# Two-layer mixer: attention, state-space scan and gated-delta recurrence in parallel

A Trainium2 kernel in Tile, and a series of changes to it. Each change is traced through the code, then its result is given.

For each of two layers the kernel normalises 18 tiles of 128 tokens, splits them into float32r high and low parts in `hi` and `lo`, and projects them in three groups of six tiles. `prep` fills 256 of the 768 columns of `hi` and `lo` per call, and the projection results go to SBUF tiles such as `gates` and `v1` and to DRAM tiles such as `zn_d`, `zt_d` and `qt_d`. Attention units, the state-space scan and the gated-delta recurrence follow, taking PSUM from `ps_s`, `ps_o` and `ps_g`, and write the mixed features to `mx_d`. An output projection multiplies them by `w_out`, applies a gate and adds the residual. Dependencies between instructions on tiles are tracked by the framework, which places every semaphore wait and lets a tile's slot be reused only after its last access.

## The inputs

The reference program's inputs, by name, type and shape:

~~~text
x: float32 [1, 2048, 1024]
c: float32 [1, 1024]
ctx: float32 [1, 256, 1024]
c_ctx: float32 [1024]
norm_w: float32 [2, 1024]
w_mod: float32 [2, 1024, 3072]
b_mod: float32 [2, 3072]
w_in: float32 [2, 1024, 3100]
conv_w: float32 [2, 3, 1408]
conv_b: float32 [2, 1408]
ssd_A_log: float32 [2, 2, 6]
ssd_dt_bias: float32 [2, 2, 6]
ssd_D: float32 [2, 6]
ssd_norm_w: float32 [2, 384]
gdn_A_log: float32 [2, 2, 4]
gdn_dt_bias: float32 [2, 2, 4]
gdn_norm_w: float32 [2, 64]
q_norm_w: float32 [2, 64]
k_norm_w: float32 [2, 64]
w_out: float32 [2, 1024, 1024]
~~~

## The kernel

This version passes the check below. Parts that the changes do not touch are left out, as marked.

~~~python
import itertools
from contextlib import ExitStack
import numpy as np
import concourse.bass as bass
import concourse.tile as tile
from concourse import mybir
from concourse._compat import with_exitstack
F32 = mybir.dt.float32
F32R = mybir.dt.float32r
AF = mybir.ActivationFunctionType
ALU = mybir.AluOpType
AX = mybir.AxisListType
PSUM = bass.MemoryType.PSUM
DRAM = bass.MemoryType.DRAM
P = 128
D = 1024
KD = D // P
LC, LX = 256, 2048
NTOK = LC + LX
NT = NTOK // P
TC = LC // P
DEPTH = 2
EPS = 1e-6
CONV = 1408
NM = CONV // P
PROJ = 3100
# ... lines 27 to 29 left out
HS, HG, HQ, HK = 6, 4, 6, 2
GRP = [(0, 6), (6, 6), (12, 6)]
GT = 768
def rev(t):
    return TC - 1 - t if t < TC else NT + TC - 1 - t
# ... lines 35 to 55 left out
C_OFF, C_ARR = _consts()
def _rope():
    f = (np.float32(10000.0) ** (-np.arange(16, dtype=np.float32) / np.float32(16))).astype(np.float32)
    t = np.arange(LX)
    ang = np.stack([(t // 64).astype(np.float32)[:, None] * f, (t % 64).astype(np.float32)[:, None] * f], axis=1)
    c = np.cos(ang.astype(np.float64)).astype(np.float32)
    s = np.sin(ang.astype(np.float64)).astype(np.float32)
    ce = np.stack([c, c], axis=2).reshape(LX, 64)
    se = np.stack([-s, s], axis=2).reshape(LX, 64)
    return np.ascontiguousarray(np.concatenate([ce, se], axis=1))
R_ARR = _rope()
E_ARR = np.ascontiguousarray(np.broadcast_to(np.eye(32, dtype=np.float32).reshape(1, 1024), (P, 1024)))
@with_exitstack
def hybrid_kernel(ctx, tc, x, c, ctx_in, c_ctx, norm_w, w_mod, b_mod, w_in, conv_w, conv_b, ssd_A_log,
# ... lines 70 to 75 left out
    const = ctx.enter_context(tc.tile_pool(reuse_waits="tile", name="const", bufs=1))
    lay = ctx.enter_context(tc.tile_pool(reuse_waits="tile", name="lay", bufs=2))
    dram = ctx.enter_context(tc.tile_pool(name="dram", bufs=1, space=DRAM))
    cst = const.tile([P, C_ARR.shape[1]], F32, name="cst")
    nc.sync.dma_start(cst, cst_in)
    def cc(n):
        o, w = C_OFF[n]
        return cst[:, o:o + w]
    ident = cc("ident")
    identr = const.tile([P, P], F32R, name="identr")
    nc.vector.tensor_copy(identr, ident)
    mhalf = const.tile([P, 32], F32, name="mhalf")
    nc.gpsimd.memset(mhalf, -0.5)
    def rsqrt(out_ap, in_ap, n):
        nc.gpsimd.tensor_tensor(out=out_ap, in0=in_ap, in1=mhalf[:, :n], op=ALU.pow)
    sc = const.tile([P, KD, 2], F32, name="sc")
    with tc.tile_pool(reuse_waits="tile", name="ini", bufs=1) as ini:
        cl = ini.tile([P, 2, KD], F32, name="cl")
        nc.sync.dma_start(cl[:, 0, :], c.rearrange("o (p k) -> p (o k)", p=P))
        nc.sync.dma_start(cl[:, 1, :], c_ctx.rearrange("(p k) -> p k", p=P))
        th = ini.tile([P, 2, KD], F32, name="th")
# ... lines 97 to 99 left out
    xr_d = dram.tile([NTOK, D], F32, name="xr_d")
    cv_d = dram.tile([CONV, NTOK], F32, name="cv_d")
    zn_d = dram.tile([NT, P, 640], F32, name="zn_d")
    zt_d = dram.tile([384, NTOK], F32, name="zt_d")
    qt_d = dram.tile([P, HQ, NTOK], F32, name="qt_d")
    pre_d = dram.tile([NT, P, 3, 4, 64], F32, name="pre_d")
    cd_d = dram.tile([NT, 4, 32, 4, 32], F32, name="cd_d")
    xd_d = dram.tile([2, NT, 4, 32, 2, 4, 32], F32, name="xd_d")
    gt_d = dram.tile([DEPTH, P, 2, D], F32, name="gt_d")
    kt_d = dram.tile([256, NTOK], F32, name="kt_d")
    sm_d = dram.tile([4, 2, 512], F32, name="sm_d")
    unit_no = itertools.count()
    xn_d = dram.tile([NT, P, 384], F32, name="xn_d")
    mx_d = dram.tile([D, NTOK], F32, name="mx_d")
    def src_tile(l, t):
        if l > 0:
            return xr_d[t * P:(t + 1) * P, :]
        if t < TC:
            return ctx_in[0, t * P:(t + 1) * P, :]
        return x[0, (t - TC) * P:(t - TC + 1) * P, :]
    def layer_vectors(l, ps=None):
        lv = lay.tile([P, 80], F32, name="lv")
        mod = lay.tile([P, 16, 2], F32, name="mod")
        rowv = lay.tile([P, 46], F32, name="rowv")
        qkw = lay.tile([P, 8, 64], F32, name="qkw", bufs=1)
        with ExitStack() as vx:
            vp = vx.enter_context(tc.tile_pool(reuse_waits="tile", name="vec", bufs=1, side="right"))
            if ps is None:
                pool = vx.enter_context(tc.tile_pool(reuse_waits="tile", name="vps0", bufs=1, space=PSUM))
                ps = lambda name: pool.tile([P, 512], F32, name=name)
            rows = vp.tile([80, P], F32, name="rows")
# ... lines 131 to 150 left out
    def modulation(l, L, ps=None, parts=(0, 1)):
# ... lines 152 to 154 left out
        with ExitStack() as vx:
            if ps is None:
                pool = vx.enter_context(tc.tile_pool(reuse_waits="tile", name="vps1", bufs=2, space=PSUM))
                ps = lambda name: pool.tile([P, 512], F32, name=name)
            wmp = vx.enter_context(tc.tile_pool(reuse_waits="tile", name="wm", bufs=2, side="right"))
            for nb in range(12):
                if (0 if nb < 8 else 1) not in parts:
                    continue
                wt = wmp.tile([P, KD, 256], F32, name="wmt")
# ... lines 164 to 175 left out
                else:
                    bg = wmp.tile([P, 256], F32, name="bg")
                    nc.scalar.dma_start(bg, b_mod[l:l + 1, nb * 256:(nb + 1) * 256].to_broadcast([P, 256]))
                    for j in range(1 if last else 2):
# ... lines 180 to 183 left out
                        go = wmp.tile([P, 256], F32, name="go")
                        nc.vector.tensor_tensor(out=go, in0=pg, in1=bg, op=ALU.add)
                        nc.sync.dma_start(gt_d[l, :, j, (nb - 8) * 256:(nb - 7) * 256], go)
    for l in range(DEPTH):
        last = l == DEPTH - 1
        if l == 0:
            L = layer_vectors(0)
# ... lines 191 to 193 left out
        kv = kvx.enter_context(tc.tile_pool(reuse_waits="tile", name="kv", bufs=1))
        khh = kv.tile([P, HK, NTOK], F32R, name="khh")
        klo = kv.tile([65, HK, NTOK], F32R, name="klo")
        v1 = kv.tile([P, NT, 192], F32, name="v1")
        gates = lay.tile([P, NT, 28], F32, name="gates", bufs=1)
# ... lines 199 to 201 left out
        with ExitStack() as ax:
            hp = ax.enter_context(tc.tile_pool(reuse_waits="tile", name="hp", bufs=1))
            wp = ax.enter_context(tc.tile_pool(reuse_waits="tile", name="wp", bufs=2))
            xp = ax.enter_context(tc.tile_pool(reuse_waits="tile", name="xp", bufs=2))
            cp = ax.enter_context(tc.tile_pool(reuse_waits="tile", name="cp", bufs=2))
            npool = ax.enter_context(tc.tile_pool(reuse_waits="tile", name="np", bufs=2))
            pmm = ax.enter_context(tc.tile_pool(reuse_waits="tile", name="pmm", bufs=5, space=PSUM))
            ptr = ax.enter_context(tc.tile_pool(reuse_waits="tile", name="ptr", bufs=3, space=PSUM))
            halo = hp.tile([P, NM, 2], F32, name="halo")
            hi = hp.tile([P, KD, GT], F32R, name="hi")
            lo = hp.tile([P, KD, GT], F32R, name="lo")
# ... lines 213 to 217 left out
            def qk_tile(t, ps, h0, nh):
                W = nh * 64
                sq = npool.tile([P, 5, 64], F32, name="qsq", tag="qsq", bufs=1)
                nc.scalar.activation(out=sq[:, :nh, :].rearrange("p h d -> p (h d)"), in_=ps[:, :W], func=AF.Square)
                ss = npool.tile([P, 2, 5], F32, name="qss")
                nc.vector.tensor_reduce(ss[:, 0, :nh], sq[:, :nh, :], axis=AX.X, op=ALU.add)
                nc.vector.tensor_scalar(out=ss[:, 0, :nh], in0=ss[:, 0, :nh], scalar1=1.0 / 64, scalar2=EPS,
                                        op0=ALU.mult, op1=ALU.add)
                rsqrt(ss[:, 1, :nh], ss[:, 0, :nh], nh)
                xq = npool.tile([P, 5, 64], F32, name="xq")
                nc.vector.tensor_tensor(out=xq[:, :nh, :], in0=ps[:, :W].rearrange("p (h d) -> p h d", d=64),
                                        in1=ss[:, 1, :nh, None].to_broadcast([P, nh, 64]), op=ALU.mult)
                nc.gpsimd.tensor_tensor(out=xq[:, :nh, :], in0=xq[:, :nh, :], in1=qkw[:, h0:h0 + nh, :], op=ALU.mult)
                if t >= TC:
                    rp = npool.tile([P, 2, 64], F32, name="rp")
                    nc.scalar.dma_start(rp, rope_in[(t - TC) * P:(t - TC + 1) * P, :].rearrange("p (a d) -> p a d", a=2))
                    rb = npool.tile([P, 5, 64], F32, name="rb", bufs=1)
                    xv = xq[:, :nh, :].rearrange("p h (a s f) -> p h a s f", a=2, s=2)
                    rv = rb[:, :nh, :].rearrange("p h (a s f) -> p h a s f", a=2, s=2)
                    sv = rp[:, 1, :].rearrange("p (a s f) -> p a s f", a=2, s=2)
                    for s in range(2):
                        nc.vector.tensor_tensor(out=rv[:, :, :, s, :], in0=xv[:, :, :, 1 - s, :],
                                                in1=sv[:, None, :, s, :].to_broadcast([P, nh, 2, 16]), op=ALU.mult)
                    nc.gpsimd.tensor_tensor(out=xq[:, :nh, :], in0=xq[:, :nh, :],
                                            in1=rp[:, 0:1, :].to_broadcast([P, nh, 64]), op=ALU.mult)
                    nc.vector.tensor_tensor(out=xq[:, :nh, :], in0=xq[:, :nh, :], in1=rb[:, :nh, :], op=ALU.add)
                nq = min(nh, HQ - h0)
                hl = npool.tile([P, 5, 2, 64], F32R, name="hl")
                nc.scalar.copy(out=hl[:, :nq, 0, :], in_=xq[:, :nq, :])
                nc.vector.tensor_tensor(out=hl[:, :nq, 1, :], in0=xq[:, :nq, :], in1=hl[:, :nq, 0, :].bitcast(F32), op=ALU.subtract)
                if nh > nq:
                    nc.scalar.copy(out=hl[:, 1:3, :, :], in_=xq[:, 1:3, None, :].to_broadcast([P, 2, 2, 64]))
                    nc.vector.tensor_tensor(out=hl[:, 3:5, :, :], in0=xq[:, 1:3, None, :].to_broadcast([P, 2, 2, 64]),
                                            in1=hl[:, 1:3, :, :].bitcast(F32), op=ALU.subtract)
                qo = npool.tile([P, 5, P], F32R, name="qo", bufs=1)
                ts = slice(t * P, (t + 1) * P)
                for a, b in ((0, 3), (3, 5)):
                    pt = ptr.tile([P, 4, P], F32R, name="ptq", tag="pt")
                    for i in range(a, b):
                        nc.tensor.transpose(pt[:, i - a, :], hl[:, i, :, :].rearrange("p a d -> p (a d)"), identr)
                    pf = pt.bitcast(F32)
                    if nh == nq:
                        nc.scalar.copy(out=qo[:, a:b, :], in_=pf[:, 0:b - a, :])
                    elif a == 0:
                        nc.scalar.copy(out=qo[:, 0:1, :], in_=pf[:, 0:1, :])
                        nc.scalar.copy(out=khh[:, :, ts], in_=pf[:, 1:3, :])
                    else:
                        nc.scalar.copy(out=klo[0:64, :, ts], in_=pf[0:64, 0:2, :])
                nc.sync.dma_start(qt_d[:, h0:h0 + nq, ts], qo[:, :nq, :].bitcast(F32))
            def prep(t0, tb):
                j = 1 if t0 + tb < TC else 0
                xs = []
                for u in range(2):
                    t = t0 + tb + u
                    xt = xp.tile([P, D], F32, name="xt")
                    nc.sync.dma_start(xt, src_tile(l, t))
                    sq = xp.tile([P, D], mybir.dt.bfloat16, name="sq", bufs=1)
                    ss = xp.tile([P, 2], F32, name="ss", bufs=4)
                    nc.scalar.activation(out=sq, in_=xt, func=AF.Square, accum_out=ss[:, 0:1])
                    nc.vector.tensor_scalar(out=ss[:, 0:1], in0=ss[:, 0:1], scalar1=1.0 / D, scalar2=EPS,
                                            op0=ALU.mult, op1=ALU.add)
                    rsqrt(ss[:, 1:2], ss[:, 0:1], 1)
                    nc.vector.tensor_scalar(out=xt, in0=xt, scalar1=ss[:, 1:2], scalar2=None, op0=ALU.mult)
                    xs.append(xt)
                sl = slice(tb * P, tb * P + 256)
                for k2 in range(KD // 2):
                    pt = ptr.tile([P, 2, 256], F32, name="pt")
                    for kq in range(2):
                        k = 2 * k2 + kq
                        for u in range(2):
                            nc.tensor.transpose(pt[:, kq, u * P:(u + 1) * P], xs[u][:, k * P:(k + 1) * P], ident)
                    ht = xp.tile([P, 2, 256], F32, name="ht")
                    for kq in range(2):
                        k = 2 * k2 + kq
                        nc.scalar.activation(out=ht[:, kq, :], in_=pt[:, kq, :], func=AF.Identity,
                                             bias=mod[:, k, j:j + 1], scale=mod[:, 8 + k, j:j + 1])
                    ks = slice(2 * k2, 2 * k2 + 2)
                    nc.vector.tensor_copy(hi[:, ks, sl], ht)
                    nc.vector.tensor_tensor(out=lo[:, ks, sl], in0=ht, in1=hi[:, ks, sl].bitcast(F32), op=ALU.subtract)
            prep(0, 0)
            prep(0, 2)
            prep(0, 4)
            for g, (t0, ntl) in enumerate(GRP):
                for bi, (kind, c0, w, arg) in enumerate(blocks):
                    wh = wp.tile([P, KD, w], F32R, name="wh", tag="wh")
                    wl = wp.tile([P, KD, w], F32R, name="wl", tag="wl")
                    for kh in range(2):
                        ks = slice(4 * kh, 4 * kh + 4)
                        wt = wp.tile([P, 4, w], F32, name="wt", tag="wt")
                        nc.sync.dma_start(wt, w_l[:, ks, c0:c0 + w])
                        nc.scalar.copy(out=wh[:, ks, :], in_=wt)
                        nc.vector.tensor_tensor(out=wl[:, ks, :], in0=wt, in1=wh[:, ks, :].bitcast(F32), op=ALU.subtract)
                    if kind == "n":
                        for u in range(ntl):
                            t = t0 + u
                            if bi == len(blocks) - 1 and g < 2 and u in (2, 4):
                                prep(GRP[g + 1][0], u - 2)
                            if last and t < TC and arg in (0, 2):
                                continue
                            ps = pmm.tile([P, w], F32, name="ps", tag="ps")
# ... lines 318 to 323 left out
                            if arg < 2:
                                zw = 334 if arg == 0 else 50
                                zn = npool.tile([P, 334], F32, name="zn", tag="zn")
                                if arg == 0:
                                    nc.scalar.activation(out=zn, in_=ps, func=AF.Tanh, scale=0.5)
                                    nc.vector.scalar_tensor_tensor(out=zn, in0=zn, scalar=1.0, in1=ps, op0=ALU.add, op1=ALU.mult)
                                    nc.sync.dma_start(zn_d[t, :, 0:334], zn)
                                else:
# ... lines 332 to 337 left out
                                    if last and t < TC:
                                        continue
# ... lines 340 to 344 left out
                            else:
                                if arg == 2:
                                    qk_tile(t, ps, 0, 5)
                                else:
# ... lines 349 to 351 left out
                        if bi == len(blocks) - 1 and g < 2:
                            prep(GRP[g + 1][0], 4)
                    else:
                        for m in range(w // P):
                            ch = c0 // P + m
                            if kind == "t":
                                W = GT + 3
                                raw = cp.tile([P, W], F32, name="raw")
# ... lines 360 to 367 left out
                            for sb, (s0, sn) in enumerate(((0, 256), (256, 512)) if g == 0 else ((0, 384), (384, 384))):
                                if last and g == 0 and sb == 0 and (kind == "z" or ch in (4, 5, 6)):
                                    if kind == "t":
                                        nc.gpsimd.memset(raw[:, 1:257], 0.0)
                                    continue
                                ps = pmm.tile([P, sn], F32, name="ps", tag="ps")
                                n = 0
# ... lines 375 to 379 left out
                                if kind == "z":
                                    z = cp.tile([P, 512], F32, name="z", tag="z", bufs=1)
                                    nc.scalar.activation(out=z[:, :sn], in_=ps, func=AF.Tanh, scale=0.5)
                                    nc.vector.scalar_tensor_tensor(out=z[:, :sn], in0=z[:, :sn], scalar=1.0, in1=ps,
                                                                   op0=ALU.add, op1=ALU.mult)
                                    nc.sync.dma_start(zt_d[(arg + m) * P:(arg + m + 1) * P,
                                                           t0 * P + s0:t0 * P + s0 + sn], z[:, :sn])
                                else:
                                    d0 = s0 + 2 if g else s0 + 1 + sb
                                    nc.scalar.copy(out=raw[:, d0:d0 + sn], in_=ps)
                            if kind == "t":
                                nc.gpsimd.tensor_copy(halo[:, ch, :], raw[:, 768:770])
                                n0 = GT if g < 2 else GT + 1
                                acc = cp.tile([P, GT + 1], F32, name="acc", tag="acc", bufs=1)
                                th = cp.tile([P, GT + 1], F32, name="th", bufs=1)
# ... lines 395 to 407 left out
                                else:
                                    b0 = t0 * P - 1
                                    nc.sync.dma_start(cv_d[r0, b0:b0 + n0], th[:, :n0])
        if l == dbg_layer and "cv" in dbg:
            nc.sync.dma_start(dbg["cv"], cv_d); nc.sync.dma_start(dbg["zn"], zn_d); nc.sync.dma_start(dbg["zt"], zt_d)
            nc.sync.dma_start(dbg["qt"], qt_d); nc.sync.dma_start(dbg["gates"], gates)
            nc.sync.dma_start(dbg["khh"], khh.bitcast(F32)); nc.sync.dma_start(dbg["klo"], klo.bitcast(F32)); nc.sync.dma_start(dbg["v1"], v1)
        if stop == "A" and l == dbg_layer:
            kvx.close()
            return
        with ExitStack() as bx:
            ap_ = bx.enter_context(tc.tile_pool(reuse_waits="tile", name="ap", bufs=2))
            ps_s = bx.enter_context(tc.tile_pool(reuse_waits="tile", name="ps_s", bufs=3, space=PSUM))
            ps_o = bx.enter_context(tc.tile_pool(reuse_waits="tile", name="ps_o", bufs=1, space=PSUM))
            ps_g = bx.enter_context(tc.tile_pool(reuse_waits="tile", name="ps_g", bufs=4, space=PSUM))
            def slot(name):
                return ps_g.tile([P, 512], F32, name=name, tag="g")
            def unit_max(h, q0, qn, k0t, k1t, st):
                kvh = h // 3
                ob = 0 if kvh == 0 else 64
                q2 = ap_.tile([P, 512], F32R, name="q2")
                nc.sync.dma_start(q2[:, :qn].bitcast(F32), qt_d[:, h, q0:q0 + qn])
                zs = ap_.tile([P, 512], F32, name="zs")
                nc.sync.dma_start(zs[ob:ob + 64, :qn], zt_d[h * 64:(h + 1) * 64, q0:q0 + qn])
                qm = ap_.tile([65, 512], F32R, name="qm")
                nc.gpsimd.tensor_copy(qm[0:64, :qn], q2[0:64, :qn].bitcast(F32))
                st.update(q2=q2, zs=zs, qm=qm)
                kn = (k1t - k0t) * P
                pieces = [(a, min(512, kn - a)) for a in range(0, kn, 512)]
                nm = ap_.tile([P, 4], F32, name="nm")
                for u in range(qn // P):
                    mx = ap_.tile([P, 8], F32, name="mx", bufs=4)
                    for i, (a, n) in enumerate(pieces):
                        pq = ps_s.tile([P, 512], F32, name="pq", tag="s")
                        nc.tensor.matmul(pq[:, :n], q2[:, u * P:(u + 1) * P], khh[:, kvh, k0t * P + a:k0t * P + a + n],
                                         start=True, stop=True)
                        nc.vector.tensor_reduce(mx[:, i:i + 1], pq[:, :n], axis=AX.X, op=ALU.max)
                        yield
                    nc.vector.tensor_reduce(nm[:, u:u + 1], mx[:, 0:len(pieces)], axis=AX.X, op=ALU.max)
                nc.vector.tensor_scalar(out=nm[:, :qn // P], in0=nm[:, :qn // P], scalar1=-1.0, scalar2=None, op0=ALU.mult)
                pm = ps_s.tile([P, 512], F32, name="pm", tag="s")
                for u in range(qn // P):
                    nc.tensor.matmul(pm[64:65, u * P:(u + 1) * P], nm[:, u:u + 1], ident, start=True, stop=True)
                nc.vector.tensor_copy(qm[64:65, :qn], pm[64:65, :qn])
                yield
            def unit_main(h, q0, qn, k0t, k1t, st):
# ... lines 454 to 456 left out
                po = ps_o.tile([P, 512], F32, name="po")
                pend = []
                def pv():
                    kt, pe = pend.pop(0)
                    nc.tensor.matmul(po[:, :qn], v1[:, kt, kvh * 64:kvh * 64 + P], pe[:, :qn], start=(kt == k0t), stop=(kt == k1t - 1))
                for kt in range(k0t, k1t):
                    ks = slice(kt * P, (kt + 1) * P)
                    pt = ps_s.tile([P, 512], F32, name="pst", tag="s")
                    nc.tensor.matmul(pt[:, :qn], khh[:, kvh, ks], q2[:, :qn], start=True, stop=False)
                    nc.tensor.matmul(pt[:, :qn], klo[:, kvh, ks], qm[:, :qn], start=False, stop=True)
                    pe = ap_.tile([P, 512], F32, name="pe", bufs=4)
# ... lines 468 to 473 left out
                os_ = ap_.tile([P, 512], F32, name="os_")
# ... lines 475 to 477 left out
                rs = ap_.tile([P, 2, 4], F32, name="rs")
                rc = ap_.tile([P, 512], F32, name="rc")
# ... lines 480 to 504 left out
            gp = bx.enter_context(tc.tile_pool(reuse_waits="tile", name="gp", bufs=1))
            ot0 = TC if last else 0
            sp = gp.tile([P, NT, 20], F32, name="sp")
            al = gp.tile([P, NT, 20], F32, name="al")
            be = gp.tile([P, NT, 8], F32, name="be")
            ecum = gp.tile([P, NT, 12], F32, name="ecum")
            dtd = gp.tile([P, NT, 12], F32, name="dtd")
            etg = gp.tile([P, NT, 2, 3], F32, name="etg")
            egc = gp.tile([P, NT, 2, 4], F32, name="egc")
            kdc = gp.tile([P, NT, 2, 4], F32, name="kdc")
            dsc = gp.tile([P, NT, 2, 4], F32, name="dsc")
            def gating():
                with tc.tile_pool(reuse_waits="tile", name="gw", bufs=1) as gw:
                    xg = gw.tile([P, NT, 20], F32, name="xg")
                    nc.vector.tensor_tensor(out=xg, in0=gates[:, :, 0:20], in1=rowv[:, None, 0:20].to_broadcast([P, NT, 20]), op=ALU.add)
                    e = gw.tile([P, NT, 20], F32, name="e")
                    nc.scalar.activation(out=e, in_=xg, func=AF.Abs)
                    nc.scalar.activation(out=e, in_=e, func=AF.Exp, scale=-1.0)
                    u = gw.tile([P, NT, 20], F32, name="u")
# ... lines 524 to 528 left out
                    w = gw.tile([P, NT * 20], F32, name="w")
                    nc.vector.tensor_tensor(out=w, in0=uf, in1=uf, op=ALU.mult)
                    p_ = gw.tile([P, NT * 20], F32, name="p_")
# ... lines 532 to 538 left out
                    na = gw.tile([P, 20], F32, name="na")
# ... lines 540 to 544 left out
                    def sums(mask, o, n):
                        pa = slot("pa")
                        nc.tensor.matmul(pa[:, 0:NT * n], mask, al[:, :, o:o + n], start=True, stop=True)
                        return pa[:, 0:NT * n].rearrange("p (t h) -> p t h", h=n)
                    eg = gw.tile([P, NT, 8], F32, name="eg")
                    ek = gw.tile([P, NT, 8], F32, name="ek")
# ... lines 551 to 574 left out
            def ssd_states(S):
                with tc.tile_pool(reuse_waits="tile", name="sw1", bufs=2) as sw:
                    nc.gpsimd.memset(S[:, 0, :, :], 0.0)
                    for t in range(NT):
                        xb = sw.tile([P, 4, P], F32, name="xb")
# ... lines 580 to 583 left out
                        xn = sw.tile([P, 6, 64], F32, name="xn")
                        nc.scalar.copy(out=xn.rearrange("p h d -> p (h d)"), in_=pt[:, 0:384])
                        bn = sw.tile([P, P], F32, name="bn")
# ... lines 587 to 589 left out
                        xd = sw.tile([P, 2, 6, 64], F32, name="xd")
# ... lines 591 to 599 left out
                    for p in range(NT - 1):
                        tm = sw.tile([P, 6, 64], F32, name="tm")
# ... lines 602 to 605 left out
            def ssd_out(S):
                with tc.tile_pool(reuse_waits="tile", name="sw2", bufs=2) as sw:
                    for t in range(ot0, NT):
                        tr = rev(t)
                        bc = sw.tile([P, 2, P], F32, name="bc")
                        nc.sync.dma_start(bc, cv_d[384:640, t * P:(t + 1) * P].rearrange("(m p) n -> p m n", p=P))
                        xn = sw.tile([P, 6, 64], F32, name="xn2")
                        nc.sync.dma_start(xn.rearrange("p h d -> p (h d)"), xn_d[t])
                        zz = sw.tile([P, 384], F32, name="zz")
                        nc.sync.dma_start(zz, zn_d[t, :, 0:384])
                        rf = sw.tile([P, 6, P], F32, name="rf")
                        rb = sw.tile([P, 6, P], F32, name="rb")
                        m1 = sw.tile([P, 6, P], F32, name="m1")
                        nc.gpsimd.tensor_tensor(out=m1, in0=cc("geb")[:, None, :].to_broadcast([P, 6, P]),
                                                in1=sp[:, tr, 6:12, None].to_broadcast([P, 6, P]), op=ALU.mult)
                        for h in range(6):
                            nc.scalar.activation(out=rf[:, h, :], in_=cc("lef"), func=AF.Copy, scale=al[:, t, h:h + 1])
                            nc.scalar.activation(out=rb[:, h, :], in_=cc("geb"), func=AF.Copy, scale=al[:, tr, 6 + h:7 + h])
                        for h in range(6):
                            nc.vector.scalar_tensor_tensor(out=m1[:, h, :], in0=cc("lef"), scalar=sp[:, t, h:h + 1], in1=m1[:, h, :],
                                                           op0=ALU.mult, op1=ALU.add)
                        wq = sw.tile([P, 2, 3, P], F32, name="wq")
                        t1 = sw.tile([P, 2, 3, 64], F32, name="t1")
                        t2 = sw.tile([P, 2, 3, 64], F32, name="t2")
                        xD = sw.tile([P, 6, 64], F32, name="xD")
                        nc.gpsimd.tensor_tensor(out=xD, in0=xn, in1=rowv[:, 40:46, None].to_broadcast([P, 6, 64]), op=ALU.mult)
                        for g in range(2):
# ... lines 633 to 638 left out
                            ee = sw.tile([P, 3, P], F32, name="ee")
                            nc.scalar.activation(out=ee.rearrange("p h n -> p (h n)"), in_=pd[:, 0:384], func=AF.Exp)
                            nc.vector.tensor_tensor(out=wq[:, g], in0=m1[:, h3, :], in1=pd[:, None, 384:512].to_broadcast([P, 3, P]), op=ALU.mult)
                            nc.vector.tensor_tensor(out=wq[:, g], in0=wq[:, g], in1=ee, op=ALU.mult)
                            po2 = slot("po2")
                            nc.tensor.matmul(po2[:, 0:192], bc[hs, 1, :], S[hs, t, 0, :], start=True, stop=True)
                            nc.tensor.matmul(po2[:, 192:384], bc[hs, 1, :], S[hs, tr, 1, :], start=True, stop=True)
                            for tt, o, r, c0 in ((t1, 0, t, 0), (t2, 6, tr, 192)):
                                nc.vector.tensor_tensor(out=tt[:, g], in0=po2[:, c0:c0 + 192].rearrange("p (h d) -> p h d", d=64),
                                                        in1=ecum[:, r, o + 3 * g:o + 3 * g + 3, None].to_broadcast([P, 3, 64]), op=ALU.mult)
                        yf = t1.rearrange("p g h d -> p (g h d)")
                        y2 = t2.rearrange("p g h d -> p (g h d)")
                        nc.gpsimd.tensor_tensor(out=y2, in0=y2, in1=xD.rearrange("p h d -> p (h d)"), op=ALU.add)
                        nc.gpsimd.tensor_tensor(out=yf, in0=yf, in1=y2, op=ALU.add)
                        py = slot("py")
                        for h in range(6):
                            nc.tensor.matmul(py[:, h * 64:(h + 1) * 64], wq[:, h // 3, h % 3, :], xn[:, h, :], start=True, stop=True)
                        nc.vector.tensor_tensor(out=yf, in0=py[:, 0:384], in1=yf, op=ALU.add)
                        nc.vector.tensor_tensor(out=yf, in0=yf, in1=zz, op=ALU.mult)
                        sq = sw.tile([P, 2], F32, name="sq")
                        nc.scalar.activation(out=y2, in_=yf, func=AF.Square, accum_out=sq[:, 0:1])
                        nc.vector.tensor_scalar(out=sq[:, 0:1], in0=sq[:, 0:1], scalar1=1.0 / 384, scalar2=4 * EPS, op0=ALU.mult, op1=ALU.add)
                        rsqrt(sq[:, 1:2], sq[:, 0:1], 1)
                        nc.vector.tensor_scalar(out=yf, in0=yf, scalar1=sq[:, 1:2], scalar2=None, op0=ALU.mult)
                        pt = slot("pt")
                        mt = sw.tile([P, 3, P], F32, name="mt")
                        for m in range(3):
                            nc.tensor.transpose(pt[:, m * P:(m + 1) * P], yf[:, m * P:(m + 1) * P], ident)
                        for m in range(3):
                            nc.scalar.activation(out=mt[:, m, :], in_=pt[:, m * P:(m + 1) * P], func=AF.Copy, scale=lv[:, 76 + m:77 + m])
                        nc.sync.dma_start(mx_d[0:384, t * P:(t + 1) * P].rearrange("(m p) n -> p m n", p=P), mt)
            def bch(a):
                return a[:, :, None].to_broadcast([P, 4, 64])
            def bcm(n):
                return cc(n)[:, None, :].to_broadcast([P, 4, 64])
            def gdn_pre(kn, rq):
                with tc.tile_pool(reuse_waits="tile", name="gw1", bufs=2) as gw:
                    for t in range(NT):
# ... lines 677 to 679 left out
                        kq = gw.tile([P, 2, 2, P], F32, name="kq")
                        kv_ = gw.tile([P, 4, P], F32, name="kv_")
# ... lines 682 to 691 left out
                        sq = gw.tile([P, 8, 64], F32, name="sqg")
                        c0 = 256 - nq * 64
                        nc.scalar.activation(out=sq[:, 4 - nq:8, :].rearrange("p h d -> p (h d)"), in_=pt[:, c0:512], func=AF.Square)
                        ss = gw.tile([P, 2, 8], F32, name="ssg")
# ... lines 696 to 702 left out
                        pre = gw.tile([P, 3, 4, 64], F32, name="pre")
# ... lines 704 to 710 left out
                        rf = gw.tile([P, 4, 64], F32, name="rfg")
                        rb = gw.tile([P, 4, 64], F32, name="rbg")
# ... lines 713 to 717 left out
                        ee = gw.tile([P, 4, 64], F32, name="eeg")
                        nc.scalar.activation(out=ee.rearrange("p h n -> p (h n)"), in_=pd[:, 0:256], func=AF.Exp)
                        m1 = gw.tile([P, 4, 64], F32, name="m1g")
                        m2 = gw.tile([P, 4, 64], F32, name="m2g")
                        nc.gpsimd.tensor_tensor(out=m1, in0=bcm("clt"), in1=bch(be[:, t, 0:4]), op=ALU.mult)
                        nc.gpsimd.tensor_tensor(out=m2, in0=bcm("cgt"), in1=bch(be[:, tr, 4:8]), op=ALU.mult)
                        nc.gpsimd.tensor_tensor(out=m1, in0=m1, in1=m2, op=ALU.add)
                        nc.gpsimd.tensor_tensor(out=m1, in0=m1, in1=ee, op=ALU.mult)
                        for a in range(2):
                            pg = slot("pg")
# ... lines 728 to 735 left out
                            nc.vector.tensor_tensor(out=pre[:, 1].rearrange("p (m a) n -> p m a n", a=2)[:, :, a, :], in0=pgv[:, :, 0, :],
                                                    in1=m1.rearrange("p (m a) n -> p m a n", a=2)[:, :, a, :], op=ALU.mult)
                            if wo_:
                                nc.vector.tensor_tensor(out=pre[:, 0].rearrange("p (m a) n -> p m a n", a=2)[:, :, a, :], in0=pgv[:, :, 1, :],
                                                        in1=ee.rearrange("p (m a) n -> p m a n", a=2)[:, :, a, :], op=ALU.mult)
                        k0 = 0 if wo_ else 1
                        nc.sync.dma_start(pre_d[t, :, k0:3], pre[:, k0:3])
                        for b in range(4):
                            nc.scalar.dma_start(cd_d[t, b], pre[32 * b:32 * b + 32, 1, :, (b % 2) * 32:(b % 2) * 32 + 32])
            def gdn_solve():
                for t0, ntl in ((0, 2), (2, 8), (10, 8)):
                    nb = ntl * 4
                    np_ = nb * 4
                    with tc.tile_pool(reuse_waits="tile", name="gs", bufs=1, side="right") as gs:
                        N = gs.tile([P, 32, 32], F32, name="N")
                        X = gs.tile([P, 2, 32, 32], F32, name="X")
                        tm = gs.tile([P, 256], F32, name="tmg")
# ... lines 753 to 756 left out
                        for m in range(31, 0, -1):
                            n = 32 - m
                            tv = tm[:np_, 0:m * n].rearrange("p (a b) -> p a b", b=n)
                            nc.vector.tensor_tensor(out=tv, in0=N[:np_, 0:m, m:m + 1].to_broadcast([np_, m, n]),
                                                    in1=X[:np_, 0, m:m + 1, m:32].to_broadcast([np_, m, n]), op=ALU.mult)
                            nc.vector.tensor_tensor(out=X[:np_, 0, 0:m, m:32], in0=X[:np_, 0, 0:m, m:32], in1=tv, op=ALU.subtract)
                        for m in range(31):
                            n, r = m + 1, 31 - m
                            tv = tm[:np_, 0:r * n].rearrange("p (a b) -> p a b", b=n)
                            nc.vector.tensor_tensor(out=tv, in0=N[:np_, m + 1:32, m:m + 1].to_broadcast([np_, r, n]),
                                                    in1=X[:np_, 1, m:m + 1, 0:n].to_broadcast([np_, r, n]), op=ALU.mult)
                            nc.vector.tensor_tensor(out=X[:np_, 1, m + 1:32, 0:n], in0=X[:np_, 1, m + 1:32, 0:n], in1=tv, op=ALU.subtract)
                        for d in range(2):
                            nc.vector.tensor_copy(N[:np_], X[:np_, d].rearrange("p a b -> p b a"))
                            for h in range(4):
                                nc.sync.dma_start(xd_d[d, t0:t0 + ntl, :, :, 0, h, :].rearrange("t b j i -> (t b) j i"), X[h * nb:(h + 1) * nb, d])
                                nc.sync.dma_start(xd_d[d, t0:t0 + ntl, :, :, 1, h, :].rearrange("t b j i -> (t b) j i"), N[h * nb:(h + 1) * nb])
            def gdn_chain(kn, rq):
                with ExitStack() as gx:
                    gr = gx.enter_context(tc.tile_pool(reuse_waits="tile", name="gr2", bufs=1))
                    gw = gx.enter_context(tc.tile_pool(reuse_waits="tile", name="gw2", bufs=2))
                    o = gr.tile([P, NT, 4, 64], F32, name="o")
                    xf = [[gr.tile([P, 4, 64], F32, name=f"xf{i}{d}") for d in range(2)] for i in range(2)]
# ... lines 780 to 782 left out
                    St = gw.tile([P, 4, 64], F32, name="St")
                    nc.gpsimd.memset(St, 0.0)
                    for u in range(NT):
# ... lines 786 to 788 left out
                        xt = gw.tile([P, 4, 32], F32, name="xt_")
                        cf = gw.tile([P, 4, 32], F32, name="cf")
# ... lines 791 to 797 left out
                        kq = gw.tile([P, 2, 4, P], F32, name="kqc")
# ... lines 799 to 804 left out
                        vc = gw.tile([P, 2, 4, 64], F32, name="vc")
                        aa = []
                        for d in range(2):
# ... lines 808 to 810 left out
                            if want_o:
                                eq = gw.tile([P, 4, 64], F32, name=f"eq{d}")
                                nc.scalar.dma_start(eq, pre_d[tl[d], :, 0])
                                mm = gw.tile([P, 4, 64], F32, name="mm")
# ... lines 815 to 823 left out
                        vt = gw.tile([P, 4, 32], F32, name="vt")
# ... lines 825 to 839 left out
                        for s in range(2):
# ... lines 841 to 845 left out
                            def rows(kk):
                                for h in range(4):
                                    for d in range(2):
                                        hs = slice(d * 64, d * 64 + 64)
                                        nc.tensor.matmul(p1v[half[d], kk, h, :], kq[hs, kk, h, half[d]], St[hs, h, :], start=True, stop=True)
                            rows(0)
                            r = gw.tile([P, 4, 64], F32, name="r")
# ... lines 853 to 859 left out
                            vd = gw.tile([P, 4, 64], F32, name="vd")
                            nc.vector.tensor_tensor(out=vd, in0=p2v, in1=kb, op=ALU.mult)
                            Sn = gw.tile([P, 4, 64], F32, name="St")
# ... lines 863 to 869 left out
                            if want_o:
                                rows(1)
                                vn = gw.tile([P, 4, 64], F32, name="vn")
                                nc.scalar.copy(out=vn, in_=p2v)
                                t2 = gw.tile([P, 4, 64], F32, name="t2g")
# ... lines 875 to 891 left out
            def gdn_out(t, o, rq, gw):
                zz = gw.tile([P, 4, 64], F32, name="zzg")
                nc.sync.dma_start(zz, zn_d[t, :, 384:640].rearrange("p (h d) -> p h d", d=64))
                sq = gw.tile([P, 4, 64], F32, name="sqo")
                nc.scalar.activation(out=sq, in_=o[:, t], func=AF.Square)
                ss = gw.tile([P, 2, 4], F32, name="sso")
# ... lines 898 to 904 left out
                on = gw.tile([P, 4, 64], F32, name="on")
# ... lines 906 to 909 left out
                mt = gw.tile([P, 2, P], F32, name="mto")
# ... lines 911 to 913 left out
            if 1 not in skip:
                gating()
                with tc.tile_pool(reuse_waits="tile", name="gr1", bufs=1) as gr1:
                    kn = gr1.tile([P, NT, 4, 64], F32, name="kn")
                    rq = gr1.tile([P, NT, 4], F32, name="rq")
                    gdn_pre(kn, rq)
                    with tc.tile_pool(reuse_waits="tile", name="sr", bufs=1) as sr:
                        S = sr.tile([P, NT + 1, 2, 192], F32, name="S")
# ... lines 922 to 925 left out
            if stop != "B":
                modulation(l, L, ps=slot, parts=(1,))
                if not last:
                    L = layer_vectors(l + 1, ps=slot)
# ... lines 930 to 932 left out
            if stop != "B":
                dw = bx.enter_context(tc.tile_pool(reuse_waits="tile", name="dw", bufs=1))
                dp = bx.enter_context(tc.tile_pool(reuse_waits="tile", name="dp", bufs=2))
                woh = dw.tile([P, KD, D], F32R, name="woh")
                wol = dw.tile([P, KD, D], F32R, name="wol")
                gate = dw.tile([P, 2, D], F32, name="gate")
# ... lines 939 to 941 left out
                for k in range(KD):
                    wt = dp.tile([P, D], F32, name="wot", bufs=1)
                    nc.sync.dma_start(wt, wo[:, k, :])
                    nc.scalar.copy(out=woh[:, k, :], in_=wt)
                    nc.vector.tensor_tensor(out=wol[:, k, :], in0=wt, in1=woh[:, k, :].bitcast(F32), op=ALU.subtract)
                for t in range(ot0, NT):
                    mt = dp.tile([P, KD, P], F32, name="mtd", bufs=1)
                    nc.sync.dma_start(mt, mx_d[:, t * P:(t + 1) * P].rearrange("(k p) n -> p k n", p=P))
                    mh = dp.tile([P, KD, P], F32R, name="mh")
                    ml = dp.tile([P, KD, P], F32R, name="ml")
                    nc.scalar.copy(out=mh, in_=mt)
                    nc.vector.tensor_tensor(out=ml, in0=mt, in1=mh.bitcast(F32), op=ALU.subtract)
                    xt = dp.tile([P, D], F32, name="xtd")
                    nc.scalar.dma_start(xt, src_tile(l, t))
                    ot = dp.tile([P, D], F32, name="ot", bufs=1)
                    for n in range(2):
# ... lines 958 to 960 left out
                        for k in range(KD):
                            for a, w in ((mh, woh), (mh, wol), (ml, woh)):
                                nc.tensor.matmul(ps, a[:, k, :], w[:, k, ns], start=(i == 0), stop=(i == 3 * KD - 1))
                                i += 1
                        nc.vector.tensor_tensor(out=ot[:, ns], in0=ps, in1=gate[:, 1 if t < TC else 0, ns], op=ALU.mult)
                    nc.vector.tensor_tensor(out=xt, in0=ot, in1=xt, op=ALU.add)
                    if last:
                        nc.sync.dma_start(out[0, (t - TC) * P:(t - TC + 1) * P, :], xt)
                    else:
                        nc.sync.dma_start(xr_d[t * P:(t + 1) * P, :], xt)
        if l == dbg_layer and "mix" in dbg:
            m0, m1 = dbg.get("mix0", 0), dbg.get("mix1", 1024)
            nc.sync.dma_start(dbg["mix"][m0:m1, :], mx_d[m0:m1, :])
        if stop == "B" and l == dbg_layer:
            kvx.close()
            return
        kvx.close()
_INS = ['x', 'c', 'ctx', 'c_ctx', 'norm_w', 'w_mod', 'b_mod', 'w_in', 'conv_w', 'conv_b', 'ssd_A_log', 'ssd_dt_bias',
        'ssd_D', 'ssd_norm_w', 'gdn_A_log', 'gdn_dt_bias', 'gdn_norm_w', 'q_norm_w', 'k_norm_w', 'w_out']
_OUTS = [((1, 2048, 1024), 'float32')]
def kernel(**inputs):
# ... lines 982 to 989 left out
    for name, a in given:
        arrays[f"in_{name}_dram"] = a
        args.append(nc.dram_tensor(f"in_{name}_dram", a.shape, _mybir.dt.from_np(a.dtype), kind="ExternalInput").ap())
    for i, (shape, dtype) in enumerate(_OUTS):
        dt = _mybir.dt.from_np(np.dtype(dtype))
        args.append(nc.dram_tensor(f"out_{i}_dram", shape, dt, kind="ExternalOutput").ap())
    with _tile.TileContext(nc, schedule_with_timeline_sim=True) as tc:
        hybrid_kernel(tc, *args)
    r = _run(nc, [arrays], core_ids=[0])
    got = tuple(r.results[0][f"out_{i}_dram"] for i in range(len(_OUTS)))
    return got[0]
~~~

## The check

Each version is built for the chip and then run in the instruction-level simulator with its race detector on. The run must end, and the outputs must be finite and agree with the reference within bounds. A version can fail by a data race (a PSUM bank conflict among them), a semaphore race, a deadlock, NaN or inf, wrong values, a read of memory that it has not written, or a refusal by the build. The simulator fills memory that was never written with NaN and refuses most reads of bytes that still belong to an earlier tile. Tile gives a tile its slot at its first write; tiles of one tag take their slots in the order in which the code first writes them, while other ready work may be reordered; a deadlock over slots is found when the kernel is built.

## Change 1, to the kernel above

~~~diff
--- before.py
+++ after.py
@@ -749,23 +749,23 @@
                     with tc.tile_pool(reuse_waits="tile", name="gs", bufs=1, side="right") as gs:
                         N = gs.tile([P, 32, 32], F32, name="N")
                         X = gs.tile([P, 2, 32, 32], F32, name="X")
-                        tm = gs.tile([P, 256], F32, name="tmg")
+                        tm = gs.tile([P, 2, 256], F32, name="tmg")
                         for h in range(4):
                             nc.sync.dma_start(N[h * nb:(h + 1) * nb], cd_d[t0:t0 + ntl, :, :, h, :].rearrange("t b j i -> (t b) j i"))
                         for d in range(2):
                             nc.sync.dma_start(X[:, d].rearrange("p a b -> p (a b)"), eye_in)
                         for m in range(31, 0, -1):
                             n = 32 - m
-                            tv = tm[:np_, 0:m * n].rearrange("p (a b) -> p a b", b=n)
+                            tv = tm[:np_, 0, 0:m * n].rearrange("p (a b) -> p a b", b=n)
                             nc.vector.tensor_tensor(out=tv, in0=N[:np_, 0:m, m:m + 1].to_broadcast([np_, m, n]),
                                                     in1=X[:np_, 0, m:m + 1, m:32].to_broadcast([np_, m, n]), op=ALU.mult)
                             nc.vector.tensor_tensor(out=X[:np_, 0, 0:m, m:32], in0=X[:np_, 0, 0:m, m:32], in1=tv, op=ALU.subtract)
                         for m in range(31):
                             n, r = m + 1, 31 - m
-                            tv = tm[:np_, 0:r * n].rearrange("p (a b) -> p a b", b=n)
-                            nc.vector.tensor_tensor(out=tv, in0=N[:np_, m + 1:32, m:m + 1].to_broadcast([np_, r, n]),
+                            tv = tm[:np_, 1, 0:r * n].rearrange("p (a b) -> p a b", b=n)
+                            nc.gpsimd.tensor_tensor(out=tv, in0=N[:np_, m + 1:32, m:m + 1].to_broadcast([np_, r, n]),
                                                     in1=X[:np_, 1, m:m + 1, 0:n].to_broadcast([np_, r, n]), op=ALU.mult)
-                            nc.vector.tensor_tensor(out=X[:np_, 1, m + 1:32, 0:n], in0=X[:np_, 1, m + 1:32, 0:n], in1=tv, op=ALU.subtract)
+                            nc.gpsimd.tensor_tensor(out=X[:np_, 1, m + 1:32, 0:n], in0=X[:np_, 1, m + 1:32, 0:n], in1=tv, op=ALU.subtract)
                         for d in range(2):
                             nc.vector.tensor_copy(N[:np_], X[:np_, d].rearrange("p a b -> p b a"))
                             for h in range(4):
~~~

The change moves the second substitution loop of `gdn_solve` from the vector engine to GpSimd and gives each loop its own half of a doubled `tm`. Two things are to be checked: whether every product fits its 256-element half of `tm` apart from the other loop's, and whether the later copy into `N` waits until the GpSimd loop has finished reading `N` and writing `X[:, 1]`.

The first loop writes `tm[:np_, 0, 0:m * n]` with `n = 32 - m`, and m * (32 - m) peaks at m = 16 with 256 elements. The second writes `tm[:np_, 1, 0:r * n]`, where (31 - m) * (m + 1) peaks at m = 15, again 16 * 16 = 256. Index 0 and index 1 are bytes 0 to 1023 and 1024 to 2047 of the tile in each partition. The loops also update `X[:np_, 0]` and `X[:np_, 1]` apart, and both only read `N`, so neither writes what the other touches. Every GpSimd operand is an SBUF tile on partitions 0 to `np_` - 1, so each core keeps to its own 16 partitions.

The copy into `N` runs on the vector engine. For d = 0 it overwrites `N`, which the GpSimd products read: a write after read. For d = 1 it reads `X[:np_, 1]`, which the GpSimd subtractions write: a read after write. All are pool tiles, so the dependency tracker gives the copies semaphore waits on those GpSimd instructions. The d = 1 copy likewise waits for the four DMAs that read `N` for d = 0.

Verdict: it passes the check.

Result: the version passed the check.

## Change 2, on top of change 1

This one passes the check and is taken as given; some later changes start from it.

~~~diff
--- before.py
+++ after.py
@@ -417,9 +417,9 @@
             return
         with ExitStack() as bx:
             ap_ = bx.enter_context(tc.tile_pool(reuse_waits="tile", name="ap", bufs=2))
-            ps_s = bx.enter_context(tc.tile_pool(reuse_waits="tile", name="ps_s", bufs=3, space=PSUM))
+            ps_s = bx.enter_context(tc.tile_pool(reuse_waits="tile", name="ps_s", bufs=4, space=PSUM))
             ps_o = bx.enter_context(tc.tile_pool(reuse_waits="tile", name="ps_o", bufs=1, space=PSUM))
-            ps_g = bx.enter_context(tc.tile_pool(reuse_waits="tile", name="ps_g", bufs=4, space=PSUM))
+            ps_g = bx.enter_context(tc.tile_pool(reuse_waits="tile", name="ps_g", bufs=3, space=PSUM))
             def slot(name):
                 return ps_g.tile([P, 512], F32, name=name, tag="g")
             def unit_max(h, q0, qn, k0t, k1t, st):
@@ -654,7 +654,7 @@
                         for h in range(6):
                             nc.tensor.matmul(py[:, h * 64:(h + 1) * 64], wq[:, h // 3, h % 3, :], xn[:, h, :], start=True, stop=True)
                         nc.vector.tensor_tensor(out=yf, in0=py[:, 0:384], in1=yf, op=ALU.add)
-                        nc.vector.tensor_tensor(out=yf, in0=yf, in1=zz, op=ALU.mult)
+                        nc.gpsimd.tensor_tensor(out=yf, in0=yf, in1=zz, op=ALU.mult)
                         sq = sw.tile([P, 2], F32, name="sq")
                         nc.scalar.activation(out=y2, in_=yf, func=AF.Square, accum_out=sq[:, 0:1])
                         nc.vector.tensor_scalar(out=sq[:, 0:1], in0=sq[:, 0:1], scalar1=1.0 / 384, scalar2=4 * EPS, op0=ALU.mult, op1=ALU.add)
@@ -969,8 +969,8 @@
                     else:
                         nc.sync.dma_start(xr_d[t * P:(t + 1) * P, :], xt)
         if l == dbg_layer and "mix" in dbg:
-            m0, m1 = dbg.get("mix0", 0), dbg.get("mix1", 1024)
-            nc.sync.dma_start(dbg["mix"][m0:m1, :], mx_d[m0:m1, :])
+            m0 = dbg.get("mix0", 0)
+            nc.sync.dma_start(dbg["mix"][m0:, :], mx_d[m0:, :])
         if stop == "B" and l == dbg_layer:
             kvx.close()
             return
~~~

## Change 3, on top of change 1

~~~diff
--- before.py
+++ after.py
@@ -639,7 +639,7 @@
                             ee = sw.tile([P, 3, P], F32, name="ee")
                             nc.scalar.activation(out=ee.rearrange("p h n -> p (h n)"), in_=pd[:, 0:384], func=AF.Exp)
                             nc.vector.tensor_tensor(out=wq[:, g], in0=m1[:, h3, :], in1=pd[:, None, 384:512].to_broadcast([P, 3, P]), op=ALU.mult)
-                            nc.vector.tensor_tensor(out=wq[:, g], in0=wq[:, g], in1=ee, op=ALU.mult)
+                            nc.gpsimd.tensor_tensor(out=wq[:, g], in0=wq[:, g], in1=ee, op=ALU.mult)
                             po2 = slot("po2")
                             nc.tensor.matmul(po2[:, 0:192], bc[hs, 1, :], S[hs, t, 0, :], start=True, stop=True)
                             nc.tensor.matmul(po2[:, 192:384], bc[hs, 1, :], S[hs, tr, 1, :], start=True, stop=True)
@@ -654,7 +654,7 @@
                         for h in range(6):
                             nc.tensor.matmul(py[:, h * 64:(h + 1) * 64], wq[:, h // 3, h % 3, :], xn[:, h, :], start=True, stop=True)
                         nc.vector.tensor_tensor(out=yf, in0=py[:, 0:384], in1=yf, op=ALU.add)
-                        nc.vector.tensor_tensor(out=yf, in0=yf, in1=zz, op=ALU.mult)
+                        nc.gpsimd.tensor_tensor(out=yf, in0=yf, in1=zz, op=ALU.mult)
                         sq = sw.tile([P, 2], F32, name="sq")
                         nc.scalar.activation(out=y2, in_=yf, func=AF.Square, accum_out=sq[:, 0:1])
                         nc.vector.tensor_scalar(out=sq[:, 0:1], in0=sq[:, 0:1], scalar1=1.0 / 384, scalar2=4 * EPS, op0=ALU.mult, op1=ALU.add)
~~~

The change moves two multiplies of `ssd_out`, `wq[:, g]` by `ee` and `yf` by `zz`, from the vector engine to GpSimd. Two things are to be checked: whether every operand of both multiplies lies in SBUF, and whether the matmuls that read `wq` and the Square that reads `yf` wait for the GpSimd results.

`wq`, `ee`, `zz` and `t1` all come from `sw`, a pool without a `space` argument and therefore in SBUF, and `yf` is a view of `t1`. PSUM values enter only in neighbouring instructions: `in1=pd[:, None, 384:512]` stays on the vector engine, Exp reads `pd[:, 0:384]` on ScalarE, and the `po2` products that fill `t1` and `t2` and the add with `in0=py[:, 0:384]` stay on the vector engine. The Trainium skill's PSUM page bars GpSimd from PSUM, and neither moved multiply names a PSUM tile.

For `wq[:, g]` the vector engine writes, GpSimd reads it with `ee` and rewrites it, and the six matmuls into `py` read `wq[:, h // 3, h % 3, :]`. For `yf` the vector add writes, GpSimd multiplies by the DMA-filled `zz`, and Square reads. Each step is a read after write on a pool tile, so the later engine gets a semaphore wait on the earlier one.

`ee` has two slots and is written twice per `t`. Its third Exp waits for the GpSimd multiply that read the first, which stands earlier in the code and needs nothing later, so no circle forms.

Verdict: it passes the check.

Result: the version passed the check.

## Change 4, on top of change 2

~~~diff
--- before.py
+++ after.py
@@ -335,8 +335,6 @@
                                     nc.vector.tensor_copy(gates[:, rev(t), 16:20], ps[:, 322:326])
                                     nc.vector.tensor_copy(gates[:, t, 20:24], ps[:, 326:330])
                                     nc.vector.tensor_copy(gates[:, rev(t), 24:28], ps[:, 330:334])
-                                    if last and t < TC:
-                                        continue
                                     for o0, s0, n0 in ((0, 0, 50), (50, 62, 256)):
                                         nc.scalar.activation(out=zn[:, o0:o0 + n0], in_=ps[:, s0:s0 + n0], func=AF.Tanh, scale=0.5)
                                         nc.vector.scalar_tensor_tensor(out=zn[:, o0:o0 + n0], in0=zn[:, o0:o0 + n0], scalar=1.0,
@@ -349,8 +347,6 @@
                                     nc.vector.tensor_copy(v1[:, t, 0:64], ps[:, 192:256])
                                     nc.vector.tensor_copy(v1[:, t, 128:192], ps[:, 256:320])
                                     qk_tile(t, ps, 5, 3)
-                        if bi == len(blocks) - 1 and g < 2:
-                            prep(GRP[g + 1][0], 4)
                     else:
                         for m in range(w // P):
                             ch = c0 // P + m
@@ -639,7 +635,7 @@
                             ee = sw.tile([P, 3, P], F32, name="ee")
                             nc.scalar.activation(out=ee.rearrange("p h n -> p (h n)"), in_=pd[:, 0:384], func=AF.Exp)
                             nc.vector.tensor_tensor(out=wq[:, g], in0=m1[:, h3, :], in1=pd[:, None, 384:512].to_broadcast([P, 3, P]), op=ALU.mult)
-                            nc.vector.tensor_tensor(out=wq[:, g], in0=wq[:, g], in1=ee, op=ALU.mult)
+                            nc.gpsimd.tensor_tensor(out=wq[:, g], in0=wq[:, g], in1=ee, op=ALU.mult)
                             po2 = slot("po2")
                             nc.tensor.matmul(po2[:, 0:192], bc[hs, 1, :], S[hs, t, 0, :], start=True, stop=True)
                             nc.tensor.matmul(po2[:, 192:384], bc[hs, 1, :], S[hs, tr, 1, :], start=True, stop=True)
~~~

The change removes the last-layer skip for context tokens before the second `zn` computation, removes the call `prep(GRP[g + 1][0], 4)`, and moves the `wq` by `ee` multiply to GpSimd. Two things are to be checked: whether the `zn` data stored for those tokens leaves later reads correct, and whether all 768 columns of `hi` and `lo` hold the current group's tokens when its matmuls read them.

The removed `continue` guarded tiles 0 and 1 of the last layer, since `TC` is 2. For them `ps` already exists: the copies into `gates` just above read it. The added code computes the same `zn` formula as for any other tile, from that tile's own `ps`. In the last layer `ot0 = TC if last else 0` is 2, so `ssd_out` reads `zn_d` and the output projection reads `mx_d` from tile 2 upward. This place does no harm.

`prep(t0, tb)` writes columns `tb * P` to `tb * P + 256` of `hi` and `lo`. Inside the group loop only `prep(GRP[g + 1][0], u - 2)` with u in (2, 4) remains, giving `tb` 0 and 2: columns 0 to 511. Columns 512 to 767 are written once per layer, by `prep(0, 4)`, with tiles 4 and 5.

Column position s stands for token `t0 * P` + s, as the `zt_d` store shows. Group 1 therefore projects tiles 4 and 5 as tiles 10 and 11, and group 2 projects them as 16 and 17. The bytes are written, so nothing is refused; rows 1024 to 1279 and 1792 to 2047 of the output are mixed from other tokens' features.

Verdict: it gives wrong values.

Result: the version gave wrong values.

~~~text
output 0 (1, 2048, 1024): relative error 8.162e-01 (under 2e-2 is asked for); farthest at (0, 1073, 886): 118.12867736816406 for -53.12554168701172
~~~

## Change 5, on top of change 2

~~~diff
--- before.py
+++ after.py
@@ -310,10 +310,6 @@
                     if kind == "n":
                         for u in range(ntl):
                             t = t0 + u
-                            if bi == len(blocks) - 1 and g < 2 and u in (2, 4):
-                                prep(GRP[g + 1][0], u - 2)
-                            if last and t < TC and arg in (0, 2):
-                                continue
                             ps = pmm.tile([P, w], F32, name="ps", tag="ps")
                             n = 0
                             for k in range(KD):
@@ -335,8 +331,6 @@
                                     nc.vector.tensor_copy(gates[:, rev(t), 16:20], ps[:, 322:326])
                                     nc.vector.tensor_copy(gates[:, t, 20:24], ps[:, 326:330])
                                     nc.vector.tensor_copy(gates[:, rev(t), 24:28], ps[:, 330:334])
-                                    if last and t < TC:
-                                        continue
                                     for o0, s0, n0 in ((0, 0, 50), (50, 62, 256)):
                                         nc.scalar.activation(out=zn[:, o0:o0 + n0], in_=ps[:, s0:s0 + n0], func=AF.Tanh, scale=0.5)
                                         nc.vector.scalar_tensor_tensor(out=zn[:, o0:o0 + n0], in0=zn[:, o0:o0 + n0], scalar=1.0,
@@ -349,8 +343,6 @@
                                     nc.vector.tensor_copy(v1[:, t, 0:64], ps[:, 192:256])
                                     nc.vector.tensor_copy(v1[:, t, 128:192], ps[:, 256:320])
                                     qk_tile(t, ps, 5, 3)
-                        if bi == len(blocks) - 1 and g < 2:
-                            prep(GRP[g + 1][0], 4)
                     else:
                         for m in range(w // P):
                             ch = c0 // P + m
@@ -639,7 +631,7 @@
                             ee = sw.tile([P, 3, P], F32, name="ee")
                             nc.scalar.activation(out=ee.rearrange("p h n -> p (h n)"), in_=pd[:, 0:384], func=AF.Exp)
                             nc.vector.tensor_tensor(out=wq[:, g], in0=m1[:, h3, :], in1=pd[:, None, 384:512].to_broadcast([P, 3, P]), op=ALU.mult)
-                            nc.vector.tensor_tensor(out=wq[:, g], in0=wq[:, g], in1=ee, op=ALU.mult)
+                            nc.gpsimd.tensor_tensor(out=wq[:, g], in0=wq[:, g], in1=ee, op=ALU.mult)
                             po2 = slot("po2")
                             nc.tensor.matmul(po2[:, 0:192], bc[hs, 1, :], S[hs, t, 0, :], start=True, stop=True)
                             nc.tensor.matmul(po2[:, 192:384], bc[hs, 1, :], S[hs, tr, 1, :], start=True, stop=True)
~~~

The change removes the `prep` calls inside the group loop and the last-layer skips for context tokens in the `"n"` blocks, and moves the `wq` by `ee` multiply to GpSimd. Two things are to be checked: whether `hi` and `lo` hold each group's own tokens when its matmuls read them, and whether the added last-layer writes to `zn_d` and `qt_d` leave every later read correct.

`hi` and `lo` have `GT` = 768 columns, six tiles, and are written only in `prep`, at columns `tb * P` to `tb * P + 256`. The calls left are `prep(0, 0)`, `prep(0, 2)` and `prep(0, 4)`, which stand before `for g, (t0, ntl) in enumerate(GRP):`. They load tiles 0 to 5, the first two being context modulated with `j` = 1.

Groups 1 and 2 start at tiles 6 and 12, and their results are stored under those numbers: `zn_d[t, :, 0:334]`, `v1[:, t, 0:64]`, and `zt_d` at `t0 * P + s0`. With nothing refilling the buffers, both groups project tiles 0 to 5 again. Tiles 6 to 17, output rows 512 to 2047, receive queries, keys, values and gates of other tokens. All bytes read have been written, so the fault shows only as numbers.

The added last-layer writes concern tiles 0 and 1 in group 0, where `hi` and `lo` do hold those tiles. They fill `zn_d[t]` and `qt_d[:, h0:h0 + nq, ts]`, regions private to each tile, with that tile's own values, so this place adds no error. The stale `hi` and `lo` alone make the output wrong.

Verdict: it gives wrong values.

Result: the version gave wrong values.

~~~text
output 0 (1, 2048, 1024): relative error 1.214e+00 (under 2e-2 is asked for); farthest at (0, 563, 547): -103.74918365478516 for 83.19627380371094
~~~
